# A change to a kernel

A Trainium2 kernel in raw Bass. Each change is traced through the code before it is run; then its result is given, and at the end why.

## The inputs

From the reference program:

~~~python
D_MODEL = 1024
BATCH = 1
SEQ = 256
DEPTH = 2
HEAD_DIM = 128
MOBA_HEADS = 4
RET_HEADS = 4
MOBA_BLOCK = 256
MOBA_TOPK = 3
MOBA_QCHUNK = 32
RET_CHUNK = 128
CONV_WIDTH = 3
PEER_HEADS = 8
PEER_NKEYS = 128
PEER_NEXPERTS = PEER_NKEYS * PEER_NKEYS
PEER_TOPK = 16
PEER_DKEY = 256
PEER_TOKCHUNK = 128
ROPE_THETA = 10000.0
EPS = 1e-6
N_EVEN = (DEPTH + 1) // 2
N_ODD = DEPTH // 2
MOBA_W = MOBA_HEADS * HEAD_DIM
RET_W = RET_HEADS * HEAD_DIM
EVEN_SPLITS = (MOBA_W, MOBA_W, MOBA_W, RET_W, RET_W, RET_W, RET_W)
EVEN_IN = sum(EVEN_SPLITS)
EVEN_OUT_IN = MOBA_W + RET_W
DEPTH_2 = 1
N_META = 16
BLOCK = 128
PAD_FRONT = BLOCK - N_META
HEAD_DIM_2 = 64
FOX_HEADS = 8
SWA_Q_HEADS = 8
SWA_KV_HEADS = 2
WINDOW = 128
N_BUCKETS = 32
MAX_DISTANCE = 128
D_FF = 2816
NEG = -1e30
FORGET_BIAS_INIT = 2.0
FOX_W = FOX_HEADS * HEAD_DIM_2
SWA_QW = SWA_Q_HEADS * HEAD_DIM_2
SWA_KVW = SWA_KV_HEADS * HEAD_DIM_2
D_IN = 3 * FOX_W + FOX_HEADS + SWA_QW + 2 * SWA_KVW + 2 * D_MODEL
def setup_inputs(seed=0):
    out = dict(first_inputs(seed))
    for name, value in second_inputs(seed + 1).items():
        if name != "x":
            out[name + "_2"] = value
    return out
def setup_inputs(seed=0):
    import zlib
    import numpy as np
    out = dict(_drawn_inputs(seed))
    spreads = {}
    factors = {'norm_ffn': 4.555,
     'forget_bias_2': 38.912,
     'fox_q_norm_2': 3.734,
     'fox_k_norm_2': 4.102,
     'swa_q_norm_2': 5.887,
     'swa_k_norm_2': 5.759,
     'swa_sinks_2': 8.0}
    for name, (base, spread) in spreads.items():
        noise = np.random.default_rng([zlib.crc32(name.encode()), seed]).standard_normal(out[name].shape)
        drawn = base * np.exp(spread * noise) if base else spread * noise
        out[name] = __import__('jax').numpy.asarray(drawn.astype(out[name].dtype))
    for name, factor in factors.items():
        out[name] = (out[name] * factor).astype(out[name].dtype)
    return out
~~~

## The kernel

This version passes the check below. Parts that the changes do not touch are left out, as marked.

~~~python
from contextlib import ExitStack
import numpy as np
import concourse.bass as bass
from concourse import mybir
ALU = mybir.AluOpType
ACT = mybir.ActivationFunctionType
AX = mybir.AxisListType
F32 = mybir.dt.float32
F32R = mybir.dt.float32r
F16 = mybir.dt.float16
U32 = mybir.dt.uint32
P = 128
D = 1024
K = D // P
S = 256
META = 16
TA = META + S
XS = slice(META, TA)
ALL = slice(0, TA)
NT = S // P
EPS = 1e-6
NEG = -1e30
HEADS = 4
RING = 4
# ... lines 25 to 27 left out
NKEYS = 128
PH = 8
TOPK = 16
GATE_SCALE = 2.0 ** 15
CANDS = 4 * TOPK + 4 * (TOPK - 4)
CHUNKS = NKEYS
FF = 2816
FC = FF // P
FOXH = 8
HD2 = 64
DX = 384
DM = 272
# ... lines 40 to 66 stand in the diff
    for u in range(units + lag + 1):
        if u < units:
            items.append(("score", u))
        if u > lag and (u - lag) % NT == 0:
            items.append(("mix", (u - lag) // NT - 1))
        if lag <= u < units + lag:
            items.append(("turn", u - lag))
# ... lines 74 to 79 left out
MIX_ITEMS = [("proj", 0), ("proj", 1), ("proj", 2), ("proj", 3), ("mean", 0), ("proj", 4), ("proj", 5), ("mean", 1), ("val", 0), ("lastval", 0), ("mean", 2),
             ("proj", 6), ("mean", 3), ("proj", 7), ("mean", 4), ("val", 1), ("lastval", 1), ("mean", 5), ("proj", 8), ("mean", 6), ("forget", 0),
# ... lines 82 to 101 left out
ITEMS_OF = {"up": 1, "upcoef": 3, "pair": 1, "down": 0}
SLOTS_OF = {"up": 1, "upcoef": 1, "pair": 2, "down": 1}
# ... lines 104 to 116 left out
W0 = {}
_n = 0
for _name, _count in STAGES:
    W0[_name] = _n
    _n += _count
def plan_slots():
    slots, base = [], {}
    def linear(name, items, kinds, array, first=0):
        base[name] = len(slots)
        n = first
        for i, (kind, j) in enumerate(items):
            if kind in kinds:
                last = items.index(("lastval", j)) if ("lastval", j) in items and kind == "val" else i
                for _ in range(2 if kind == "val" else 1):
                    slots.append((array, n, D, ("item", W0[name] + last)))
                    n += 1
# ... lines 133 to 149 left out
        for x, (kind, e, h, steps) in enumerate(SEGMENTS):
# ... lines 151 to 170 left out
SLOTS, SLOT0 = plan_slots()
# ... lines 172 to 175 left out
CONST = {}
# ... lines 177 to 180 left out
    CONST[_name] = (_n, _n + _count)
    _n += _count
N_CONST = _n
# ... lines 184 to 187 left out
        self.sem, self.n = sem, 0
    def up(self):
        self.n += 1
        return 1
def build(nc, a):
    with ExitStack() as ctx:
        def sb(name, shape, dt=F32):
            return ctx.enter_context(nc.sbuf_tensor(name, shape, dt))
        def sem(name):
            return ctx.enter_context(nc.semaphore(name))
        stream = sb("stream", [P, K, TA])
# ... lines 199 to 203 left out
        const = sb("const", [P, N_CONST])
        rstd = sb("rstd", [P, TA])
# ... lines 206 to 225 left out
        keys4 = sb("keys4", [P, NKEYS, 4], F16)
        small = sb("small", [P, 16])
        ranks = sb("ranks", [P, TOPK, 4], F16)
# ... lines 229 to 232 left out
        work = ctx.enter_context(nc.psum_tensor("work", [P, 4, 512], F32))
# ... lines 234 to 236 left out
        ident, iota = cst("ident"), cst("iota")
        gains = cst("gains").rearrange("p (n k) -> p n k", k=K)
        conv = cst("conv").rearrange("p (w k) -> p w k", k=K)
        eps_col, eps64_col, eps2_col = small[:, 0:1], small[:, 1:2], small[:, 5:6]
        gain45, root4 = lead_gain[:, 0, :], lead_gain[:, 1, :]
# ... lines 242 to 255 left out
        decay = early[:, 2 * S:].rearrange("p (h n) -> p h n", h=HEADS)
# ... lines 257 to 261 left out
        silu1 = view("even", [HEADS, S])
# ... lines 263 to 268 left out
        att1_hi, att1_lo = [view("even", [2 * HEADS, S], arena_parts) for _ in range(2)]
# ... lines 270 to 320 left out
        table = view("mix", [FOXH])
        onehot = view("mix", [DTAB])
        table_out = view("mix", [DTAB])
        sinks = view("mix", [FOXH])
        w_forget = view("mix", [K, FOXH])
# ... lines 326 to 332 stand in the diff
        chunk_ready, chunk_used = sem("chunk_ready"), sem("chunk_used")
        hi_ready, lo_ready = sem("hi_ready"), sem("lo_ready")
        squares_ready, plain_ready, lead_ready = sem("squares_ready"), sem("plain_ready"), sem("lead_ready")
        square_used, raw_lead, raw_ready = sem("square_used"), sem("raw_lead"), sem("raw_ready")
        coef_read, hots_used = sem("coef_read"), sem("hots_used")
        stream_block = sem("stream_block")
        normed_ready, stream_ready = sem("normed_ready"), sem("stream_ready")
# ... lines 340 to 346 stand in the diff
        mixed_ready = sem("mixed_ready")
        zy_ready = sem("zy_ready")
        gate_diff_ready, gate_exp_ready, picks_ready = sem("gate_diff_ready"), sem("gate_exp_ready"), sem("picks_ready")
        hots_ready, hots_read = sem("hots_ready"), sem("hots_read")
# ... lines 351 to 356 left out
        gains_ready, lead_hi, lead_lo, lead_square = sem("gains_ready"), sem("lead_hi"), sem("lead_lo"), sem("lead_square")
# ... lines 358 to 364 left out
        vec = Tally(sem("vec_step"))
        own = Tally(sem("act_step"))
        def done(w):
            return bank_done[w % 4], w // 4 + 1
        def freed(w):
            return bank_free[w % 4], w // 4 + 1
        def plain(n, k, cols):
            return gate_b[:, k, :] if n in (1, 3) else normed[:, k, cols]
        def even_bank(kind, j):
            return W0["even"] + EVEN_BANKS.index((kind, j))
        def wait_bank(pe, w):
            if w >= 4:
                pe.wait_ge(*freed(w - 4))
# ... lines 378 to 386 left out
        def split_hi(act, n, i=0, slots=4, step=1):
            if n >= RING:
                act.wait_ge(*used_by_pe(n - RING, i, step))
            act.wait_ge(landed[n % RING], i * (16 * slots // RING) + 16 * (n // RING + 1))
            width = SLOTS[n][2]
            act.activation(ring_hi[:, n % RING, 0:width], ring[:, n % RING, 0:width], ACT.Copy).then_inc(hi_ready, 1)
        def split_lo(eng, n, i=0, slots=4):
            eng.wait_ge(hi_ready, i * slots + (n + 1))
            width = SLOTS[n][2]
            eng.tensor_tensor(ring_lo[:, n % RING, 0:width], ring[:, n % RING, 0:width], ring_hi[:, n % RING, 0:width].bitcast(F32), ALU.subtract).then_inc(lo_ready, 1)
        def product3(pe, out, n, k, hi, lo, start, stop, **more):
            m = n % RING
            w_hi, w_lo = ring_hi[:, m, k * P:(k + 1) * P], ring_lo[:, m, k * P:(k + 1) * P]
            pe.matmul(out, w_hi, hi, start=start, stop=False, **more)
            pe.matmul(out, w_hi, lo, start=False, stop=False, **more)
            return pe.matmul(out, w_lo, hi, start=False, stop=stop, **more)
# ... lines 403 to 410 left out
        def _(sp):
            def load(n):
                src, width = source(n)
                if n >= RING:
                    sp.wait_ge(lo_ready, n - RING + 1)
                sp.dma_start(ring[:, n % RING, 0:width], src).then_inc(landed[n % RING], 16)
            def expert_loads(l):
                for x, (kind, e, h, steps) in enumerate(SEGMENTS):
                    base, per = SLOT0[f"expert{l}.{x}"], 4 * SLOTS_OF[kind]
                    for q in range(per):
                        load(base + q)
                    with sp.Fori(0, steps // 4 - 1) as i:
                        for q in range(per, 2 * per):
                            n = base + q
# ... lines 425 to 433 stand in the diff
            n = RING
            for l in range(2):
                while n < SLOT0[f"expert{l}.0"]:
                    load(n)
# ... lines 438 to 440 left out
            while n < len(SLOTS):
                load(n)
                n += 1
            sp.wait_ge(stream_ready, 7)
            sp.dma_start(a["out"], stream[:, :, XS]).then_inc(stored, 16)
            sp.wait_ge(stored, 16)
        @block.gpsimd
        def _(pool):
# ... lines 449 to 451 left out
            for x, slots in enumerate(POOL_SLOTS):
                if x % 3 == 0:
# ... lines 454 to 457 left out
                    pool.dma_start(desk[:, 0:16 * NKEYS], a[f"subkey{x // 3}"]).then_inc(keys_in, 16)
                pool.wait_ge(lo_ready, slots[0])
# ... lines 460 to 483 left out
        def _(pe):
            def norm(n, cols):
# ... lines 486 to 499 left out
            def project_two(w, n, cols, ready, count, hi=normed_hi, lo=normed_lo, then=lambda k: None):
# ... lines 501 to 503 left out
                pe.wait_ge(lo_ready, n + 2)
                for k in range(K):
                    pe.wait_ge(ready, count + k + 1)
                    for x in range(2):
                        mm = product3(pe, work[:, (w + x) % 4, 0:width], n + x, k, hi[:, k, cols], lo[:, k, cols], k == 0, k == K - 1)
                        if k == K - 1:
                            mm.then_inc(bank_done[(w + x) % 4], 1)
# ... lines 511 to 513 left out
            def values(w, n, slots, tiles):
                wait_bank(pe, w)
                pe.wait_ge(lo_ready, n + slots)
# ... lines 517 to 526 left out
                mm.then_inc(bank_done[w % 4], 1)
            def even():
                n = SLOT0["even"]
                for kind, j in EVEN_ITEMS:
                    w = even_bank(kind, j) if (kind, j) in EVEN_BANKS else None
                    bank = work[:, w % 4, :] if w is not None else None
                    h, t = j // NT, j % NT
                    if kind == "proj":
                        project(w, n, XS, ready=first_lo if j == 0 else None)
                        n += 1
                    elif kind == "gate":
                        project(w, n, XS)
                        n += 1
                    elif kind == "val":
# ... lines 541 to 546 stand in the diff
                        wait_bank(pe, w)
                        pe.wait_ge(first_rstd, 1)
                        for t in range(NT):
                            mm = pe.transpose(bank[:, t * P:(t + 1) * P], rstd[:, t * P:(t + 1) * P], ident)
                        mm.then_inc(bank_done[w % 4], 1)
                    elif kind == "score":
                        wait_bank(pe, w)
                        pe.wait_ge(turned_ready, EVEN_PROJ.index(HEADS + h) + 1)
                        pe.matmul(bank[:, 0:P * (t + 1)], qk1[:, h, t * P:(t + 1) * P], qk1[:, HEADS + h, 0:P * (t + 1)],
                                  start=True, stop=True).then_inc(bank_done[w % 4], 1)
                    elif kind == "turn":
                        wait_bank(pe, w)
                        pe.wait_ge(probs_ready, j + 1)
                        for b in range(t + 1):
                            mm = pe.transpose(bank[:, b * P:(b + 1) * P], scores1[:, j % 4, b * P:(b + 1) * P], ident)
                        mm.then_inc(bank_done[w % 4], 1)
                    elif kind == "mix":
                        wait_bank(pe, w)
                        for t in range(NT):
                            pe.wait_ge(*freed(even_bank("turn", NT * j + t)))
                        pe.wait_ge(*freed(even_bank("val", j // 2)))
                        pe.matmul(bank[:, 0:P], val1[:, j, 0, :], prob1[:, j % 2, 0, 0:P], start=True, stop=True)
                        pe.matmul(bank[:, P:S], val1[:, j, 0, :], prob1[:, j % 2, 0, P:S], start=True, stop=False)
                        pe.matmul(bank[:, P:S], val1[:, j, 1, :], prob1[:, j % 2, 1, P:S], start=False, stop=True).then_inc(bank_done[w % 4], 1)
                    elif kind == "inner":
                        wait_bank(pe, w)
                        pe.wait_ge(turned_ready, EVEN_PROJ.index(3 * HEADS + j) + 1)
                        q, k = qk1[:, 2 * HEADS + j, :], qk1[:, 3 * HEADS + j, :]
                        pe.matmul(bank[:, 0:S], k[:, 0:P], q[:, 0:S], start=True, stop=True)
                        pe.matmul(bank[:, S:S + P], k[:, P:S], q[:, P:S], start=True, stop=True).then_inc(bank_done[w % 4], 1)
                    elif kind == "outer":
                        wait_bank(pe, w)
                        pe.wait_ge(inner_ready, j + 1)
                        pe.wait_ge(*freed(even_bank("val", (HEADS + j) // 2)))
                        v = val1[:, HEADS + j, :, :]
                        pe.matmul(bank[:, 0:P], v[:, 0, :], inner1[:, j % 2, 0:P], start=True, stop=True)
                        pe.matmul(bank[:, P:S], v[:, 0, :], inner1[:, j % 2, P:S], start=True, stop=False)
                        pe.matmul(bank[:, P:S], v[:, 1, :], inner1[:, j % 2, S:S + P], start=False, stop=True).then_inc(bank_done[w % 4], 1)
                    elif kind == "mean":
# ... lines 586 to 591 stand in the diff
                    w = W0[name] + c
                    wait_bank(pe, w)
                    for y, k in enumerate([*first, *range(K, blocks)] if c == 0 else range(blocks)):
                        if k % K == 0:
                            pe.wait_ge(lo_ready, n + k // K + 1)
                        if c == 0:
                            pe.wait_ge(*ready(k))
                        mm = product3(pe, work[:, w % 4, 0:width], n + k // K, k % K, hi(k), lo(k), y == 0, y == blocks - 1)
                        if k % K == K - 1 and k < blocks - 1 and blocks > K:
                            mm.then_inc(part_used, 1)
                    mm.then_inc(bank_done[w % 4], 1)
                    n += -(-blocks // K)
            def peer(l):
                n = SLOT0[f"query{l}"]
                for i, (kind, j) in enumerate(QUERY_ITEMS):
# ... lines 607 to 613 left out
                    elif kind == "rstd":
# ... lines 615 to 618 left out
                        mm.then_inc(bank_done[w % 4], 1)
                    else:
                        t, g = j
                        wait_bank(pe, w)
                        pe.wait_ge(keys_in, 16 * (l + 1))
# ... lines 624 to 627 left out
                        mm.then_inc(bank_done[w % 4], 1)
                def up(n, w, i=0, slots=4, step=1, coef_item=None):
                    pe.wait_ge(bank_free[w % 4], i * step + w // 4)
                    pe.wait_ge(lo_ready, i * slots + (n + 1))
                    for k in range(K):
                        mm = product3(pe, work[:, w % 4, 0:S], n, k, normed_hi[:, k, XS], normed_lo[:, k, XS], k == 0, k == K - 1)
                        if coef_item is not None and k == K // 2 - 1:
                            coefficients(*coef_item, i)
                    mm.then_inc(bank_done[w % 4], 1)
# ... lines 637 to 659 left out
                for x, (kind, e, h, steps) in enumerate(SEGMENTS):
                    w0, base, per, step = W0[f"expert{l}.{x}"], SLOT0[f"expert{l}.{x}"], 4 * SLOTS_OF[kind], ITEMS_OF[kind]
# ... lines 662 to 683 left out
                    tail = 4 if x == 0 or e is not None and e + steps == CHUNKS else 0
# ... lines 685 to 732 left out
            def mix():
                w0, n = W0["mix"], SLOT0["mix"]
# ... lines 735 to 798 left out
            def attend():
                w0, n_before = W0["att"], HEADS * NT
                pe.wait_ge(qk2_ready, 8)
                pe.wait_ge(forget_lo, 1)
                for i, (kind, u) in enumerate(ATT_ITEMS):
# ... lines 804 to 806 left out
                    if kind == "score":
# ... lines 808 to 810 left out
                        half = slice((h % 2) * HD2, (h % 2 + 1) * HD2)
# ... lines 812 to 818 left out
                        mm.then_inc(bank_done[w % 4], 1)
                        half_gate(u // 16, u % 16)
                    elif kind == "turn":
# ... lines 822 to 826 left out
                        mm.then_inc(bank_done[w % 4], 1)
                    else:
# ... lines 829 to 832 left out
                        half = slice((h % 2) * HD2, (h % 2 + 1) * HD2)
                        for t in range(NT):
                            pe.wait_ge(*freed(w0 + ATT_ITEMS.index(("turn", NT * u + t))))
                        if u == 0:
                            pe.wait_ge(*freed(W0["mix"] + MIX_ITEMS.index(("swaval", 0))))
                        for b in range(NT + 1):
                            rows, t = min(P, TA - b * P), max(b - 1, 0)
                            v = val2[0:rows, h // 2, b, (h % 2) * HD2:(h % 2 + 1) * HD2] if fox else \
                                val2[0:rows, 4, b, (h // 4) * HD2:(h // 4 + 1) * HD2]
                            mm = pe.matmul(work[half, w % 4, t * P:S], v, prob2[0:rows, u % 2, b, t:NT, :].rearrange("p t q -> p (t q)"),
                                           start=(b == 0), stop=(b == NT), skip_group_check=True)
                        mm.then_inc(bank_done[w % 4], 1)
# ... lines 845 to 854 stand in the diff
            peer(1)
            feed_forward(1, ALL)
            mix()
            attend()
            branch()
            linear("mixout", lambda k: normed_hi[:, k, XS], lambda k: normed_lo[:, k, XS], S, lambda k: (branch_ready, k + 1))
            feed_forward(2, XS)
        @block.scalar
        def _(act):
# ... lines 864 to 868 left out
            def norm(n, cols, beside=lambda k: None):
# ... lines 870 to 874 left out
                act.wait_ge(*done(w))
                act.activation(rstd[:, 0:width], work[:, w % 4, 0:width], ACT.Sqrt, bias=eps_col).then_inc(bank_free[w % 4], 1)
# ... lines 877 to 883 left out
            def load_root():
                act.activation(small[:, 6:7], eps_col, ACT.Sqrt)
            def split_and_square(name, n, cols, widths=1):
                width = cols.stop - cols.start
                load_root()
                for c in range(K + 1):
                    if c < K:
                        split_to(SLOT0[name] + (c + 1) * widths - 1)
                    if c:
                        k = c - 1
                        act.wait_ge(*freed(W0[name] + k))
                        act.activation(raw_parts[n][0][:, k, :], stream[:, k, XS], ACT.Copy, scale=gains[:, n, k:k + 1]).then_inc(raw_lead, 1)
                        if k >= 3:
                            act.wait_ge(square_used, (K - 1) * SUMMED.index(n) + k - 2)
                        act.activation(square[:, k % 2, 0:width] if k else square_sum[:, 0:width], stream[:, k, cols], ACT.Square).then_inc(squares_ready, 1)
            def empty(w, dst, src, func=ACT.Copy):
# ... lines 900 to 913 stand in the diff
                n = SLOT0["even"]
                for kind, j in EVEN_ITEMS:
                    w = even_bank(kind, j) if (kind, j) in EVEN_BANKS else None
                    bank = work[:, w % 4, :] if w is not None else None
# ... lines 918 to 920 left out
                    if kind == "proj":
# ... lines 922 to 924 left out
                        act.wait_ge(*done(w))
                        act.activation(qk1raw[:, s % 4, :], bank[:, 0:S], ACT.Copy)
                        act.activation(qk1turn[0:HD2, s % 4, :], bank[HD2:P, 0:S], ACT.Copy, scale=-1.0)
                        act.activation(qk1turn[HD2:P, s % 4, :], bank[0:HD2, 0:S], ACT.Copy).then_inc(bank_free[w % 4], 1)
                    elif kind == "val":
                        act.wait_ge(*done(w))
                        act.wait_ge(*freed(even_bank("turnr", 0)))
                        act.activation(val1[:, 2 * j:2 * j + 2, 0, :], bank[:, 0:S].rearrange("p (h d) -> p h d", h=2), ACT.Copy, scale=small[:, 2:3])
                        act.activation(val1[:, 2 * j:2 * j + 2, 1, :], bank[:, S:2 * S].rearrange("p (h d) -> p h d", h=2), ACT.Copy, scale=small[:, 3:4]).then_inc(bank_free[w % 4], 1)
                    elif kind == "rstd":
                        act.wait_ge(first_done, 1)
                        act.activation(rstd[:, 0:S], acc[:, 0, 0:S], ACT.Sqrt, bias=eps_col).then_inc(first_root, 1)
                        act.wait_ge(gains_ready, 1)
                        act.activation(root4, root4, ACT.Sqrt, bias=eps_col).then_inc(own.sem, own.up())
                        act.wait_ge(own.sem, own.n)
                    elif kind == "turnr":
                        empty(w, small[:, 2:2 + NT], bank[:, 0:S].rearrange("p (t q) -> p t q", t=NT)[:, :, 0])
                    elif kind == "exp":
# ... lines 943 to 945 left out
                    elif kind == "turn":
                        h, t = j // NT, j % NT
                        if h >= 2:
                            act.wait_ge(*done(even_bank("mix", h - 2)))
                        empty(w, prob1[:, h % 2, 0:t + 1, t * P:(t + 1) * P], bank[:, 0:(t + 1) * P].rearrange("p (b q) -> p b q", q=P))
                    elif kind == "outer":
                        empty(w, ret1[:, j, :], bank[:, 0:S])
                        act.wait_ge(*freed(w))
                        act.activation(retsq[:, j, :], ret1[:, j, :], ACT.Square).then_inc(retsq_ready, 1)
# ... lines 955 to 962 stand in the diff
                    w = w0 + i
                    if kind == "score":
                        act.wait_ge(scores_ready, n_before + u + 1)
# ... lines 966 to 969 left out
                    elif kind == "turn":
                        turn_copy(w, u, i)
                        beside(u + 3)
            def peer(l):
# ... lines 974 to 1015 left out
                for x, (kind, e, h, steps) in enumerate(SEGMENTS):
# ... lines 1017 to 1022 left out
                    w0, base, slots, step = W0[f"expert{l}.{x}"], SLOT0[f"expert{l}.{x}"], SLOTS_OF[kind], ITEMS_OF[kind]
# ... lines 1024 to 1102 left out
            def mix():
                w0, n = W0["mix"], SLOT0["mix"]
# ... lines 1105 to 1157 left out
            def attend():
                w0 = W0["att"]
# ... lines 1160 to 1194 left out
        def _(dve):
# ... lines 1196 to 1207 left out
            def norm(n, cols, beside=lambda k: None):
# ... lines 1209 to 1214 left out
                dve.reciprocal(rstd[:, 0:width], rstd[:, 0:width]).then_inc(vec.sem, vec.up())
# ... lines 1216 to 1219 left out
                for k in range(K + 1):
                    beside(k)
                    if k < K:
                        dve.scalar_tensor_tensor(plain(n, k, cols), stream[:, k, cols], gains[:, n, k:k + 1], rstd[:, 0:width], ALU.mult, ALU.mult
                                                 ).then_inc(plain_ready, 1)
                    if k:
                        dve.wait_ge(lead_ready, first + k)
# ... lines 1227 to 1240 stand in the diff
                    step()
            def even():
                n = SLOT0["even"]
                for kind, j in EVEN_ITEMS:
                    w = even_bank(kind, j) if (kind, j) in EVEN_BANKS else None
# ... lines 1246 to 1248 left out
                    elif kind == "rstd":
                        dve.wait_ge(first_root, 1)
                        dve.reciprocal(rstd[:, 0:S], rstd[:, 0:S]).then_inc(first_rstd, 1)
                        dve.wait_ge(first_rstd, 1)
                        dve.wait_ge(early_in, 16)
                        for x in (cos, sin):
                            dve.tensor_tensor(x, x, rstd[:, 0:S], ALU.mult).then_inc(vec.sem, vec.up())
                        step()
                    elif kind == "rot":
                        s = EVEN_PROJ.index(j)
                        dve.wait_ge(*freed(even_bank("proj", j)))
                        dve.tensor_tensor(qk1[:, j, :], qk1raw[:, s % 4, :], cos, ALU.mult).then_inc(vec.sem, vec.up())
                        dve.tensor_tensor(rot_tmp[:, s % 2, :], qk1turn[:, s % 4, :], sin, ALU.mult).then_inc(vec.sem, vec.up())
                        step()
                        dve.tensor_tensor(qk1[:, j, :], qk1[:, j, :], rot_tmp[:, s % 2, :], ALU.add).then_inc(turned_ready, 1)
                    elif kind == "exp":
# ... lines 1265 to 1267 left out
                        if j >= 4:
                            dve.wait_ge(*done(even_bank("turn", j - 4)))
                        dve.wait_ge(*done(b))
                        dve.scalar_tensor_tensor(row, work[:, b % 4, 0:P * (t + 1)], P ** -0.5, cst("causal")[:, (1 - t) * P:S], ALU.mult, ALU.add).then_inc(bank_free[b % 4], 1)
# ... lines 1272 to 1275 left out
                    elif kind == "norm":
# ... lines 1277 to 1281 left out
                        dve.tensor_scalar(row, row, total, None, ALU.mult).then_inc(probs_ready, 1)
                    elif kind == "out":
                        b = even_bank("mix", j)
                        dve.wait_ge(*done(b))
                        dve.tensor_copy(att1_hi[:, j, :], work[:, b % 4, 0:S]).then_inc(vec.sem, vec.up())
                        step()
                        dve.tensor_tensor(att1_lo[:, j, :], work[:, b % 4, 0:S], att1_hi[:, j, :].bitcast(F32), ALU.subtract).then_inc(bank_free[b % 4], 1)
                    elif kind == "decay":
                        b = even_bank("inner", j)
                        dve.wait_ge(*done(b))
                        if j >= 2:
                            dve.wait_ge(*done(even_bank("outer", j - 2)))
                        dve.tensor_tensor(inner1[:, j % 2, :], work[:, b % 4, 0:384], decay[:, j, :], ALU.mult).then_inc(bank_free[b % 4], 1)
                        dve.wait_ge(*freed(b))
                        dve.engine_nop().then_inc(inner_ready, 1)
                    elif kind == "unit":
                        dve.wait_ge(*freed(even_bank("mean", j)))
                        dve.reciprocal(retms[:, j, :], retms[:, j, :]).then_inc(vec.sem, vec.up())
                        step()
# ... lines 1301 to 1308 stand in the diff
                        dve.tensor_tensor(ret1[:, j, :], ret1[:, j, :], silu1[:, j, :], ALU.mult).then_inc(vec.sem, vec.up())
                        step()
                        parts(HEADS + j, slice(0, S), ret1[:, j, :], mixed_ready, att1_hi, att1_lo)
            def soft_rows(items, name, scores, n_before, term, width_of, sink, out, beside=lambda u: None):
                w0 = W0[name]
                normalised = [0]
                def normalise_to(last):
                    while normalised[0] <= last:
# ... lines 1317 to 1322 left out
                        dve.tensor_scalar(row, row, total, None, ALU.mult).then_inc(probs_ready, 1)
                        normalised[0] += 1
                for i, (kind, u) in enumerate(items):
# ... lines 1326 to 1328 left out
                    if kind == "score":
                        normalise_to(u - 2)
                        if u >= 4:
                            dve.wait_ge(*done(w0 + items.index(("turn", u - 4))))
                        dve.wait_ge(*done(w))
                        dve.scalar_tensor_tensor(row, work[:, w % 4, 0:n], *term(u)).then_inc(bank_free[w % 4], 1)
# ... lines 1335 to 1394 left out
            def choose(l):
# ... lines 1396 to 1407 left out
                for t in range(NT):
# ... lines 1409 to 1458 left out
                    gate = chosen[:, t, 2, :].rearrange("p (k h) -> p h k", h=PH)
# ... lines 1460 to 1465 left out
            def peer(l):
# ... lines 1467 to 1513 left out
                for x, (kind, e, h, steps) in enumerate(SEGMENTS):
                    if x == 0:
                        continue
                    w0, base, slots, pace = W0[f"expert{l}.{x}"], SLOT0[f"expert{l}.{x}"], SLOTS_OF[kind], ITEMS_OF[kind]
# ... lines 1518 to 1607 left out
            def feed_forward(x, cols):
                width = cols.stop - cols.start
                for i, (kind, c) in enumerate(FFN_ITEMS):
                    split_to(SLOT0[f"ffn{x}"] + i)
                    w = W0[f"ffn{x}"] + i
                    if kind == "ffgate":
# ... lines 1614 to 1617 left out
                        elif 8 <= c <= 10:
                            half = 4 >> (c - 8)
# ... lines 1620 to 1645 left out
            def mix():
                w0, n = W0["mix"], SLOT0["mix"]
                dve.wait_ge(const2_in, 16 * 7)
                for i, (kind, j) in enumerate(MIX_ITEMS):
# ... lines 1650 to 1676 left out
                    elif kind == "table":
                        lo, hi = ((0, DX), (DX, DTAB))[j]
                        dve.wait_ge(*done(w))
                        dve.tensor_copy(table_out[0:FOXH, lo:hi], work[0:FOXH, w % 4, 0:hi - lo]).then_inc(bank_free[w % 4], 1)
                        dve.wait_ge(*freed(w))
                        dve.engine_nop().then_inc(table_ready, 1)
            def attend():
                def out(w, u):
                    x, h = u // FOXH, u % FOXH
                    half = slice((h % 2) * HD2, (h % 2 + 1) * HD2)
                    src = work[half, w % 4, 0:S]
                    dve.tensor_copy(att2_hi[half, x, h // 2, :], src).then_inc(vec.sem, vec.up())
                    step()
                    dve.tensor_tensor(att2_lo[half, x, h // 2, :], src, att2_hi[half, x, h // 2, :].bitcast(F32), ALU.subtract).then_inc(bank_free[w % 4], 1)
# ... lines 1691 to 1699 left out
                soft_rows(ATT_ITEMS, "att", scores2, HEADS * NT, term, lambda u: META + P * (u % NT + 1), lambda u: u >= FOXH * NT, out,
                          lambda u: split_to(SLOT0["gates"] + (u - 1) // 2))
            def branch():
                for c in range(K):
# ... lines 1704 to 1707 left out
                    for x in range(2):
                        dve.wait_ge(*done(w + x))
                        dve.tensor_tensor(mix_t[:, b, x, :], work[:, (w + x) % 4, 0:S], gate2[x][:, c, :], ALU.mult).then_inc(bank_free[(w + x) % 4], 1)
                    for x in range(2):
                        dve.wait_ge(*freed(w + x))
# ... lines 1713 to 1723 stand in the diff
            even()
            residual("evenout", 1, XS, squares=1)
            peer(0)
            odd()
# ... lines 1728 to 1731 left out
            norm(6, ALL, first_rows)
# ... lines 1733 to 1736 left out
            norm(7, XS)
            feed_forward(2, XS)
            residual("ffn2out", 7, XS, 0.5, 3)
def fixed_arrays():
    f = np.float32
    c = {"ident": np.eye(P, dtype=f), "inv_d": np.full((P, P), 1.0 / D, f), "inv_head": np.full((P, P), 1.0 / P, f)}
    half = P // 2
    c["inv_half"] = np.kron(np.eye(2), np.full((HD2, HD2), 1.0 / HD2)).astype(f)
    c["iota"] = np.tile(np.arange(P, dtype=f), (P, 1))
# ... lines 1746 to 1770 left out
def kernel(**inputs):
# ... lines 1772 to 1779 left out
    const, late = fixed_arrays()
    gains = [x["norm_mix"][0], x["norm_ffn"][0], x["norm_mix"][1], x["norm_ffn"][1], x["final_norm"],
# ... lines 1782 to 1828 left out
~~~

## The check

Each version is built for the chip and then run in the instruction-level simulator with its race detector on. The run must end, and the outputs must be finite and agree with the reference within bounds. A version can fail by a data race, a semaphore race, a deadlock, NaN or inf, wrong values, a read of memory that it has not written, or a refusal by the build. The simulator fills memory that was never written with NaN and refuses most reads of bytes that still belong to an earlier tile.

## Change 1, to the kernel above

~~~diff
--- before.py
+++ after.py
@@ -40,27 +40,32 @@
 DTAB = DX + DM
 NB = 32
 EVEN_ITEMS = [
-    ("proj", 0), ("proj", 4), ("sum", 0), ("proj", 1), ("rstd", 0), ("rot", 0), ("rot", 4), ("proj", 5), ("rot", 1), ("turnr", 0),
-    ("score", 0), ("proj", 2), ("exp", 0), ("rot", 5), ("norm", 0),
-    ("turn", 0), ("score", 1), ("proj", 6), ("exp", 1), ("rot", 2), ("norm", 1),
-    ("turn", 1), ("score", 2), ("val", 0), ("exp", 2), ("rot", 6), ("norm", 2),
-    ("mix", 0), ("turn", 2), ("score", 3), ("proj", 3), ("exp", 3), ("norm", 3), ("out", 0),
-    ("turn", 3), ("score", 4), ("proj", 7), ("exp", 4), ("rot", 3), ("norm", 4),
-    ("turn", 4), ("score", 5), ("val", 1), ("exp", 5), ("rot", 7), ("norm", 5),
-    ("mix", 1), ("turn", 5), ("score", 6), ("proj", 8), ("exp", 6), ("norm", 6), ("out", 1),
-    ("mix", 2), ("turn", 6), ("score", 7), ("proj", 12), ("exp", 7), ("rot", 8), ("norm", 7), ("out", 2),
-    ("turn", 7), ("val", 2), ("rot", 12),
-    ("mix", 3), ("inner", 0), ("proj", 9), ("decay", 0), ("out", 3),
-    ("outer", 0), ("proj", 13), ("rot", 9), ("proj", 10), ("rot", 13),
-    ("mean", 0), ("inner", 1), ("proj", 14), ("decay", 1), ("rot", 10), ("unit", 0),
-    ("outer", 1), ("proj", 11), ("rot", 14),
-    ("mean", 1), ("inner", 2), ("proj", 15), ("decay", 2), ("rot", 11), ("unit", 1), ("val", 3), ("rot", 15),
-    ("inner", 3), ("outer", 2), ("gate", 0), ("decay", 3), ("mean", 2), ("outer", 3), ("gate", 1), ("raw", 0), ("unit", 2),
-    ("mean", 3), ("gate", 2), ("raw", 1), ("silu", 0), ("silu", 1), ("tail", 0), ("unit", 3), ("tail", 1),
-    ("gate", 3), ("raw", 2), ("silu", 2), ("tail", 2), ("raw", 3), ("silu", 3), ("tail", 3)]
+    ("proj", 0), ("proj", 4), ("gate", 0), ("sum", 0), ("rstd", 0), ("proj", 8), ("rot", 0), ("rot", 4), ("proj", 12), ("turnr", 0),
+    ("score", 0), ("exp", 0), ("rot", 8), ("norm", 0), ("val", 0),
+    ("turn", 0), ("score", 1), ("exp", 1), ("rot", 12), ("norm", 1), ("proj", 1),
+    ("turn", 1), ("inner", 0), ("decay", 0), ("rot", 1), ("proj", 5),
+    ("mix", 0), ("out", 0), ("rot", 5), ("val", 2),
+    ("score", 2), ("exp", 2), ("outer", 0), ("norm", 2), ("proj", 9),
+    ("turn", 2), ("score", 3), ("exp", 3), ("rot", 9), ("norm", 3), ("proj", 13),
+    ("turn", 3), ("rot", 13), ("proj", 2),
+    ("mix", 1), ("out", 1), ("inner", 1), ("decay", 1), ("rot", 2), ("proj", 6),
+    ("outer", 1), ("rot", 6), ("proj", 10),
+    ("score", 4), ("exp", 4), ("rot", 10), ("norm", 4), ("val", 1),
+    ("turn", 4), ("score", 5), ("exp", 5), ("norm", 5), ("proj", 14),
+    ("turn", 5), ("mean", 0), ("mean", 1), ("unit", 0), ("rot", 14), ("proj", 11),
+    ("mix", 2), ("out", 2), ("inner", 2), ("decay", 2), ("unit", 1), ("rot", 11), ("val", 3),
+    ("outer", 2), ("proj", 15),
+    ("mean", 2), ("unit", 2), ("rot", 15), ("gate", 1),
+    ("inner", 3), ("decay", 3), ("raw", 0), ("raw", 1), ("silu", 0), ("silu", 1), ("proj", 3),
+    ("outer", 3), ("tail", 0), ("rot", 3), ("proj", 7),
+    ("mean", 3), ("unit", 3), ("tail", 1), ("rot", 7), ("gate", 2),
+    ("score", 6), ("exp", 6), ("score", 7), ("exp", 7), ("raw", 2), ("norm", 6), ("norm", 7), ("silu", 2), ("tail", 2), ("gate", 3),
+    ("turn", 6), ("turn", 7), ("raw", 3), ("silu", 3), ("mix", 3), ("out", 3), ("tail", 3)]
 EVEN_BANKS = [item for item in EVEN_ITEMS if item[0] in ("proj", "val", "gate", "turnr", "score", "turn", "mix", "inner", "outer", "mean")]
 EVEN_PROJ = [j for kind, j in EVEN_ITEMS if kind == "proj"]
 EVEN_SLOT = {"proj": lambda j: [j], "val": lambda j: [16 + 2 * j, 17 + 2 * j], "gate": lambda j: [24 + j]}
+EARLY_GATES = (0, 1)
+LATE_BLOCKS = (3, 7)
 EVEN_IN = [s for kind, j in EVEN_BANKS if kind in EVEN_SLOT for s in EVEN_SLOT[kind](j)]
 def attention_items(units, lag=3):
     items = []
@@ -326,7 +331,7 @@
         mix_y = view("after", [2, S])
         mix_t = view("after", [2, 2, S])
         x_in, early_in, meta_in = sem("x_in"), sem("early_in"), sem("meta_in")
-        const_in, const2_in, keys_in = sem("const_in"), sem("const2_in"), sem("keys_in")
+        const_in, gains_in, const2_in, keys_in = sem("const_in"), sem("gains_in"), sem("const2_in"), sem("keys_in")
         landed = [sem(f"landed{r}") for r in range(RING)]
         bank_done = [sem(f"bank_done{b}") for b in range(4)]
         bank_free = [sem(f"bank_free{b}") for b in range(4)]
@@ -340,7 +345,7 @@
         turned_ready = sem("turned_ready")
         first_hi, first_lo, first_square = sem("first_hi"), sem("first_lo"), sem("first_square")
         first_sum, first_done, first_root, first_rstd = sem("first_sum"), sem("first_done"), sem("first_root"), sem("first_rstd")
-        silu1_ready = sem("silu1_ready")
+        raw1_ready, silu1_ready = sem("raw1_ready"), sem("silu1_ready")
         scores_ready, exp_ready, probs_ready = sem("scores_ready"), sem("exp_ready"), sem("probs_ready")
         inner_ready = sem("inner_ready")
         retsq_ready, retstd_ready = sem("retsq_ready"), sem("retstd_ready")
@@ -425,9 +430,14 @@
                             array, index, _, _ = SLOTS[n]
                             sp.wait_ge(lo_ready, i * per + (n - RING + 1))
                             sp.dma_start(ring[:, n % RING, :], a[array][i * 4 + index]).then_inc(landed[n % RING], 16)
-            sp.dma_start(const[:, :], a["const"]).then_inc(const_in, 16)
-            sp.dma_start(stream[:, :, XS], a["x"]).then_inc(x_in, 16)
-            for n in range(RING):
+            g0, g1 = CONST["gains"]
+            sp.dma_start(const[:, g0:g1], a["const"][:, g0:g1]).then_inc(gains_in, 16)
+            for half in (slice(0, K // 2), slice(K // 2, K)):
+                sp.dma_start(stream[:, half, XS], a["x"][:, half, :]).then_inc(x_in, 16)
+            load(0)
+            sp.dma_start(const[:, 0:g0], a["const"][:, 0:g0]).then_inc(const_in, 16)
+            sp.dma_start(const[:, g1:], a["const"][:, g1:]).then_inc(const_in, 16)
+            for n in range(1, RING):
                 load(n)
             sp.dma_start(early, a["early"]).then_inc(early_in, 16)
             sp.dma_start(stream[:, :, 0:META], a["meta"]).then_inc(meta_in, 16)
@@ -541,6 +551,7 @@
                         values(w, n, 2, [META, META + P])
                         n += 2
                     elif kind == "sum":
+                        pe.wait_ge(const_in, 32)
                         pe.wait_ge(first_sum, 1)
                         pe.matmul(acc[:, 0, 0:S], cst("inv_d"), squares[:, 0, XS], start=True, stop=True).then_inc(first_done, 1)
                     elif kind == "turnr":
@@ -586,6 +597,20 @@
                         wait_bank(pe, w)
                         pe.wait_ge(retsq_ready, j + 1)
                         pe.matmul(bank[:, 0:S], cst("inv_head"), retsq[:, j, :], start=True, stop=True).then_inc(bank_done[w % 4], 1)
+            def even_out():
+                n, w0 = SLOT0["evenout"], W0["evenout"]
+                soon = [k for k in range(K) if k not in LATE_BLOCKS]
+                order = [(c, k) for ks in (soon, LATE_BLOCKS) for c in range(2) for k in ks] + [(c, k) for c in range(2, K) for k in range(K)]
+                for c, k in order:
+                    w = w0 + c
+                    if k == 0:
+                        wait_bank(pe, w)
+                        pe.wait_ge(lo_ready, n + c + 1)
+                    if c == 0:
+                        pe.wait_ge(*(freed(even_bank("mix", k)) if k < HEADS else (mixed_ready, k - HEADS + 1)))
+                    mm = product3(pe, work[:, w % 4, 0:S], n + c, k, att1_hi[:, k, :], att1_lo[:, k, :], k == 0, k == K - 1)
+                    if k == K - 1:
+                        mm.then_inc(bank_done[w % 4], 1)
             def linear(name, hi, lo, width, ready, blocks=K, first=range(K)):
                 n = SLOT0[name]
                 for c in range(K):
@@ -845,10 +870,8 @@
             def branch():
                 for c, x in [(1, 0), (0, 1), (1, 1)] + [(c, x) for c in range(2, K) for x in range(2)]:
                     branch_item(c, x)
-            pe.wait_ge(const_in, 16)
             even()
-            linear("evenout", lambda k: att1_hi[:, k, :], lambda k: att1_lo[:, k, :], S,
-                   lambda k: freed(even_bank("mix", k)) if k < HEADS else (mixed_ready, k - HEADS + 1))
+            even_out()
             peer(0)
             odd()
             linear("oddout", lambda k: z2_hi[:, k, :], lambda k: z2_lo[:, k, :], S, lambda k: (zy_ready, k + 1))
@@ -900,14 +923,14 @@
                 act.wait_ge(*done(w))
                 act.activation(dst, src, func).then_inc(bank_free[w % 4], 1)
             def first_parts():
-                act.wait_ge(const_in, 16)
-                act.wait_ge(x_in, 16)
+                load_root()
+                act.wait_ge(gains_in, 16)
                 for k in range(K):
+                    act.wait_ge(x_in, 16 * (2 * k // K + 1))
                     act.activation(normed_hi[:, k, XS], stream[:, k, XS], ACT.Copy, scale=gains[:, 0, k:k + 1]).then_inc(first_hi, 1)
                     if k == 3:
                         split_to(-2)
                 split_to(-1)
-                load_root()
                 for k in range(K):
                     act.activation(squares[:, k, XS], stream[:, k, XS], ACT.Square).then_inc(first_square, 1)
             def even():
@@ -955,8 +978,10 @@
                     elif kind == "mean":
                         act.wait_ge(*done(w))
                         act.activation(retms[:, j, :], bank[:, 0:S], ACT.Sqrt, bias=eps_col).then_inc(bank_free[w % 4], 1)
+                    elif kind == "gate" and j in EARLY_GATES:
+                        empty(w, silu1[:, j, :], bank[:, 0:S])
                     elif kind == "silu":
-                        act.wait_ge(*freed(even_bank("gate", j)))
+                        act.wait_ge(raw1_ready, j + 1)
                         act.activation(silu1[:, j, :], silu1[:, j, :], ACT.Silu).then_inc(silu1_ready, 1)
             def softmax(items, w0, name, scores, n_before, width_of, turn_copy, beside=lambda u: None):
                 for i, (kind, u) in enumerate(items):
@@ -1227,14 +1252,20 @@
                         dve.tensor_tensor(normed_lo[:, k - 1, cols], plain(n, k - 1, cols), normed_hi[:, k - 1, cols].bitcast(F32), ALU.subtract
                                           ).then_inc(normed_ready, 1)
             def first_parts():
-                dve.wait_ge(x_in, 16)
+                dve.wait_ge(gains_in, 16)
                 for k in range(K):
+                    dve.wait_ge(x_in, 16 * (2 * k // K + 1))
                     dve.wait_ge(first_hi, k + 1)
                     dve.scalar_tensor_tensor(normed_lo[:, k, XS], stream[:, k, XS], gains[:, 0, k:k + 1], normed_hi[:, k, XS].bitcast(F32), ALU.mult, ALU.subtract
                                              ).then_inc(first_lo, 1)
                     if k == 3:
                         split_to(-2)
                 split_to(-1)
+                dve.tensor_tensor(root4, gains[:, 4, :], gains[:, 4, :], ALU.mult).then_inc(gains_ready, 1)
+                dve.tensor_tensor(gain45, gains[:, 4, :], gains[:, 5, :], ALU.mult).then_inc(vec.sem, vec.up())
+                dve.wait_ge(const_in, 32)
+                dve.tensor_copy(keys4[:, :, :], iota.unsqueeze(2).to_broadcast([P, NKEYS, 4]))
+                dve.tensor_copy(ranks[:, :, :], iota[:, 0:TOPK].unsqueeze(2).to_broadcast([P, TOPK, 4]))
                 dve.wait_ge(first_square, K)
                 for half in (4, 2, 1):
                     dve.tensor_tensor(squares[:, 0:half, XS], squares[:, 0:half, XS], squares[:, half:2 * half, XS], ALU.add).then_inc(*((first_sum, 1) if half == 1 else (vec.sem, vec.up())))
@@ -1301,8 +1332,14 @@
                         dve.tensor_tensor(ret1[:, j, :], ret1[:, j, :], retms[:, j, :], ALU.mult).then_inc(vec.sem, vec.up())
                     elif kind == "raw":
                         b = even_bank("gate", j)
-                        dve.wait_ge(*done(b))
-                        dve.tensor_tensor(silu1[:, j, :], work[:, b % 4, 0:S], rstd[:, 0:S], ALU.mult).then_inc(bank_free[b % 4], 1)
+                        if j in EARLY_GATES:
+                            dve.wait_ge(*freed(b))
+                            dve.tensor_tensor(silu1[:, j, :], silu1[:, j, :], rstd[:, 0:S], ALU.mult).then_inc(raw1_ready, 1)
+                        else:
+                            dve.wait_ge(*done(b))
+                            dve.tensor_tensor(silu1[:, j, :], work[:, b % 4, 0:S], rstd[:, 0:S], ALU.mult).then_inc(bank_free[b % 4], 1)
+                            dve.wait_ge(*freed(b))
+                            dve.engine_nop().then_inc(raw1_ready, 1)
                     elif kind == "tail":
                         step()
                         dve.wait_ge(silu1_ready, j + 1)
@@ -1713,11 +1750,6 @@
                     dve.tensor_tensor(mix_y[:, b, :], mix_t[:, b, 0, :], mix_t[:, b, 1, :], ALU.add).then_inc(vec.sem, vec.up())
                     step()
                     parts(c, XS, mix_y[:, b, :], branch_ready)
-            dve.wait_ge(const_in, 16)
-            dve.tensor_tensor(root4, gains[:, 4, :], gains[:, 4, :], ALU.mult).then_inc(gains_ready, 1)
-            dve.tensor_tensor(gain45, gains[:, 4, :], gains[:, 5, :], ALU.mult).then_inc(vec.sem, vec.up())
-            dve.tensor_copy(keys4[:, :, :], iota.unsqueeze(2).to_broadcast([P, NKEYS, 4]))
-            dve.tensor_copy(ranks[:, :, :], iota[:, 0:TOPK].unsqueeze(2).to_broadcast([P, TOPK, 4]))
             for x in normed_parts:
                 dve.memset(x[:, K * TA:].bitcast(F32), 0.0)
             first_parts()
~~~

### Trace

1. The diff, in order.
 - `EVEN_ITEMS` is reordered. `EARLY_GATES` and `LATE_BLOCKS` are new. Banks, slots and `EVEN_PROJ` are derived from the list.
 - Semaphores `gains_in` and `raw1_ready` are added.
 - SP: `const` arrives in three DMAs (`gains_in` once, `const_in` twice). `stream` arrives in two DMAs, both on `x_in`. `load(0)` moves between them.
 - PE: `const_in` 32 is awaited at `sum`. `even_out()` replaces `linear("evenout")`, and the initial `const_in` wait is gone.
 - ACT: `load_root` comes first in `first_parts`, and `x_in` is awaited per half. Early gates are copied to `silu1`. `silu` waits on `raw1_ready`.
 - DVE: the same per-half waits. Constant work moves into `first_parts`. `raw` has two forms, and the block before `first_parts` is removed.

2. Rotation order. `EVEN_PROJ` becomes 0,4,8,12,1,5,9,13,2,6,10,14,11,15,3,7, and the `rot` items run 0,4,8,12,1,5,9,13,2,6,10,14,11,15,3,7, which is identical. Score h waits for the position of 4+h, and query h precedes it (0 before 4, 3 before 7). Inner j waits for 12+j, which follows 8+j. The counted `turned_ready` waits still name the right rotation.

3. Banks. Numbered in list order: proj0=0, proj4=1, gate0=2, proj8=3, proj12=4, turnr=5, score0=6, val0=7, and so on to mix1=24, score4=29, gate1=44, inner3=45, outer3=47, mean3=49, gate2=50, score6=51, score7=52, gate3=53, turn6=54, turn7=55, mix3=56. Could a late free block PE? Gate2 (50) is freed by `raw 2`, ahead of turn6 (54). Score6 (51) is freed by exp6, ahead of turn7 (55). Inner3 (45) is freed by decay3, ahead of mean3 (49). Gate3 (53) is freed by `raw 3`, ahead of evenout c0 (57). Each freeing item precedes the item that reuses its bank, so no cycle arises here.

4. Other counted orders. Norm 0..7, turn 0..7, inner 0..3, outer 0..3, mean 0..3 and tail 0..3 all stay ascending. The third `turn` head needs `done` of mix 0, which is item 14, well before turn4 (31). Mix2 needs val1 (30), outer0 needs val2 (15), and outer2 (41) needs val3 (40). All precede their users.

5. Gates. For j=0 and 1, ACT does `empty(w, silu1[:, j, :], bank[:, 0:S])`. DVE waits `freed(b)`, multiplies in place and increments `raw1_ready`. For j=2 and 3, DVE reads the bank, increments `bank_free`, waits for it and then signals with `engine_nop`. The order raw 0,1,2,3 fits `raw1_ready, j + 1`, and `silu1_ready` follows the same order. Write, multiply and Silu are each joined by a wait.

6. `even_out`. The order is c0 with k=0,1,2,4,5,6, then c1 with the same, then c0 with 3,7, then c1 with 3,7, then c2 onward. c0 starts at k=0 and stops at k=7 in bank 57%4=1; c1 is in bank 2. The accumulation groups are in different banks, so interleaving them does not clear each other's written bits. c0 k=3 waits `freed(mix 3)`, given by `out 3`; k=7 waits `mixed_ready` 4, given by `tail 3`. c1 follows both in PE order.

7. Does c1 wait for a split that sits behind c0? PE needs `lo_ready` n+2 before finishing c0. `split_to(-2)` and `split_to(-1)` in `first_parts`, before slots 0 and 1 are used, suggest a lookahead of two slots, and ACT reaches `split_to(SLOT0[name] + 1)` before waiting for c0 to be freed. The body of `split_to` and the DVE residual are left out; the printed lines show no cycle.

8. Constants. PE's first use of `ident` or `inv_d` is at `sum`, after `const_in` 32, which is the total of both DMAs. DVE copies `iota` only after `const_in` 32. `gains` columns have their own semaphore, with one DMA. ACT uses only `gains` early. `eps_col` in the early `load_root` is written on left-out lines; nothing printed decides it.

9. The x halves. SP issues, with no wait between them, `sp.dma_start(stream[:, half, XS], a["x"][:, half, :]).then_inc(x_in, 16)` for k 0..3 and for k 4..7. Consumers run `wait_ge(x_in, 16 * (2 * k // K + 1))`: k=0 gives 16, k=3 gives 6//8=0 and so 16, k=4 gives 32, k=7 gives 32. The value 32 is the total and safe.

10. Is 16 proof that the first half landed? The semaphore can reach at most 32, and both DMAs are in flight. The Trainium skill's DMA page says that a transfer runs on up to 16 SDMA engines that finish independently. It says that with two DMAs in flight on one semaphore, a wait for the first multiple can be filled by the later one's early completions, and that completion is not FIFO per issuing engine. For example, 14 increments of half 0 plus 2 of half 1 make 16 while two engines' partitions of half 0 are missing.

11. Does another line close it? ACT at k=0 waits `gains_in` 16, which belongs to an earlier DMA and says nothing about x. DVE also waits `first_hi`, which ACT raised after the same ambiguous wait. SP has no wait between the halves. The old code had a single x DMA, for which 16 was the full count. Nothing closes the question: increments of two unordered DMAs can meet the wait for 16, and the read of `stream[:, 0, XS]` is guarded only by it.

12. Weighing. The reordered list, banks, gates and output product hold as far as printed. The left-out split helpers and `eps_col` leave small doubts. The shared `x_in` with a wait at half its total exists on every schedule and comes at the first work of ACT and DVE. The forecast is a semaphore race reported on `x_in`, rather than a plain data race, because the wait itself is ambiguous.

Verdict before the run: it fails with a semaphore race (chance of passing: 24 in 100).

### Result

The version failed with a semaphore race.

~~~text
SemaphoreRace: Activation (I-14590) waits for semaphore $100 x_in >= 16, which can be met by SP (I-53) (incremented it to 16) and also by SP (I-54) (incremented it to 32): on hardware the wait may pass after either.
~~~

## Trying a fix

Steps 10 and 11 found this fault: `x_in` $100 is raised by I-53 and I-54, the two unordered DMAs of `stream`, and ACT's first wait asks 16. Each half needs its own semaphore, for ACT and DVE alike; `const_in` is awaited at its full 32 in the printed lines.

~~~diff
--- before.py
+++ after.py
@@ -331,5 +331,5 @@
         mix_y = view("after", [2, S])
         mix_t = view("after", [2, 2, S])
-        x_in, early_in, meta_in = sem("x_in"), sem("early_in"), sem("meta_in")
+        x_head, x_in, early_in, meta_in = sem("x_head"), sem("x_in"), sem("early_in"), sem("meta_in")
         const_in, gains_in, const2_in, keys_in = sem("const_in"), sem("gains_in"), sem("const2_in"), sem("keys_in")
         landed = [sem(f"landed{r}") for r in range(RING)]
@@ -433,6 +433,6 @@
             g0, g1 = CONST["gains"]
             sp.dma_start(const[:, g0:g1], a["const"][:, g0:g1]).then_inc(gains_in, 16)
-            for half in (slice(0, K // 2), slice(K // 2, K)):
-                sp.dma_start(stream[:, half, XS], a["x"][:, half, :]).then_inc(x_in, 16)
+            for half, half_in in ((slice(0, K // 2), x_head), (slice(K // 2, K), x_in)):
+                sp.dma_start(stream[:, half, XS], a["x"][:, half, :]).then_inc(half_in, 16)
             load(0)
             sp.dma_start(const[:, 0:g0], a["const"][:, 0:g0]).then_inc(const_in, 16)
@@ -927,5 +927,5 @@
                 act.wait_ge(gains_in, 16)
                 for k in range(K):
-                    act.wait_ge(x_in, 16 * (2 * k // K + 1))
+                    act.wait_ge((x_head, x_in)[2 * k // K], 16)
                     act.activation(normed_hi[:, k, XS], stream[:, k, XS], ACT.Copy, scale=gains[:, 0, k:k + 1]).then_inc(first_hi, 1)
                     if k == 3:
@@ -1255,5 +1255,5 @@
                 dve.wait_ge(gains_in, 16)
                 for k in range(K):
-                    dve.wait_ge(x_in, 16 * (2 * k // K + 1))
+                    dve.wait_ge((x_head, x_in)[2 * k // K], 16)
                     dve.wait_ge(first_hi, k + 1)
                     dve.scalar_tensor_tensor(normed_lo[:, k, XS], stream[:, k, XS], gains[:, 0, k:k + 1], normed_hi[:, k, XS].bitcast(F32), ALU.mult, ALU.subtract
~~~

Each semaphore now has one DMA, and 16 is its full count: k 0 to 3 wait on `x_head`, k 4 to 7 on `x_in`. Both engines pass both waits before the squares are summed. The patch adds one semaphore and moves no data. The greater risk is a second fault from the reordered list, from `load_root` reading `eps_col` early, or from the two-slot lookahead that `even_out` needs, all partly in left-out lines. Chance of passing: 70 in 100.

The patched version passed the check.

The pass confirms that the shared count was the fault and that the doubts about `eps_col` and the lookahead, which rest on left-out lines, did not matter for the check; the patched version was not run on a chip. The patch cures the fault: each wait of 16 is the full count of one DMA. It adds no order between the halves and gives up only one more semaphore. The printed lines show no other place to mend.

## Why change 1 failed

A wait below the total of two unordered DMAs on one semaphore does not say which of them landed. The rule comes from the Trainium skill's DMA page. Before the change, one DMA filled `stream[:, :, XS]`, so 16 was its full count and the same wait was sound.

A chip could be harmed too: ACT could read `stream[:, 0, XS]` before some engines' share has landed, which the page reports as stale partitions (not run for this kernel).

The trace in hindsight. The forecast was right, and steps 9 to 11 decided it. One detail of step 1 is wrong if "between them" means the two `stream` DMAs: `load(0)` stands after both halves and before the rest of `const`, which does not touch the verdict. Steps 7 and 8 left doubts resting on left-out lines: the body of `split_to`, the DVE residual and the writer of `eps_col`. The patched version keeps all of those lines, so its pass in the simulator settles them for the check. The same holds for the bank order of steps 3 to 6 and for `const_in`, where two DMAs share one semaphore but every printed wait asks for 32, the total.

To carry over. When a change splits one DMA into several that count on the same semaphore, check every wait below their total: unless something orders the DMAs, such a wait does not say which of them landed.
